# A change to a kernel

A Trainium2 kernel in raw Bass. Each change is traced through the code before it is run; then its result is given, and at the end why.

## The inputs

From the reference program:

~~~python
D_MODEL = 1024
BATCH = 1
SEQ = 256
DEPTH = 1
MLA_HEADS = 8
MLA_NOPE = 64
MLA_ROPE = 32
MLA_V = 64
MLA_QK = MLA_NOPE + MLA_ROPE
MLA_Q_RANK = 256
MLA_KV_RANK = 128
RET_HEADS = 4
RET_DK = 64
RET_DV = 128
CHUNK = 128
Q_BLOCK = 128
D_FF = 4 * D_MODEL
ROPE_BASE = 10000.0
EPS = 1e-5
MLA_WIDTH = MLA_HEADS * MLA_V
RET_WIDTH = RET_HEADS * RET_DV
MIX_WIDTH = MLA_WIDTH + RET_WIDTH
ALPHA = (2.0 * DEPTH) ** 0.25
BETA = (8.0 * DEPTH) ** -0.25
IN_SPLITS = (MLA_Q_RANK, MLA_KV_RANK, MLA_ROPE,
             RET_HEADS * RET_DK, RET_HEADS * RET_DK, RET_WIDTH, RET_WIDTH)
IN_WIDTH = sum(IN_SPLITS)
IN_OFFSETS = tuple(int(v) for v in np.cumsum(IN_SPLITS)[:-1])
N_META = 16
DN_HEADS = 4
DN_HEAD_DIM = 128
DN_WIDTH = DN_HEADS * DN_HEAD_DIM
DN_CONV = 4
DN_CHUNK = 64
SB_HEADS = 8
SB_HEAD_DIM = 64
SB_WIDTH = SB_HEADS * SB_HEAD_DIM
SB_BLOCK = 128
N_BRANCH = 2
IN_COLS = 4 * DN_WIDTH + 2 * DN_HEADS + 3 * SB_WIDTH + N_BRANCH * D_MODEL
COL_DN_V0 = 2 * DN_WIDTH
def setup_inputs(seed=0):
    out = dict(first_inputs(seed))
    for name, value in second_inputs(seed + 1).items():
        if name != "x":
            out[name + "_2"] = value
    return out
def setup_inputs(seed=0):
    import zlib
    import numpy as np
    out = dict(_drawn_inputs(seed))
    spreads = {}
    factors = {'b_ada': 5.507,
     'mla_q_norm': 8.0,
     'w_uq': 5.159,
     'mla_kv_norm': 8.0,
     'ret_gn_g': 8.0,
     'ret_gn_b': 33.669,
     'ln2_b': 2.765,
     'meta_tokens_2': 4.302,
     'b_gate_2': 8.0,
     'dn_a_log_2': 4.862,
     'dn_norm_g_2': 8.0,
     'ln1_b_2': 2.687,
     'router_group_b_2': 28.537,
     'router_expert_b_2': 32.023,
     'ln2_b_2': 2.852}
    for name, (base, spread) in spreads.items():
        noise = np.random.default_rng([zlib.crc32(name.encode()), seed]).standard_normal(out[name].shape)
        drawn = base * np.exp(spread * noise) if base else spread * noise
        out[name] = __import__('jax').numpy.asarray(drawn.astype(out[name].dtype))
    for name, factor in factors.items():
        out[name] = (out[name] * factor).astype(out[name].dtype)
    return out
~~~

## The kernel

This version passes the check below. Parts that the changes do not touch are left out, as marked.

~~~python
from collections import namedtuple
from contextlib import ExitStack
import numpy as np
import concourse.bass as bass
from concourse import mybir
ALU = mybir.AluOpType
ACT = mybir.ActivationFunctionType
AX = mybir.AxisListType.X
F32 = mybir.dt.float32
I32 = mybir.dt.int32
P = 128
DM = 1024
KD = DM // P
T = 2
NT = T * P
# ... lines 16 to 18 left out
QR, KVR, ROPE = 256, 128, 32
MH, NOPE, MV = 8, 64, 64
QK = NOPE + ROPE
RH, RDK, RDV = 4, 64, 128
# ... lines 23 to 26 left out
META = 16
L2 = META + NT
DH, DD = 4, 128
SH, SD = 8, 64
# ... lines 31 to 95 left out
def const_array():
# ... lines 97 to 99 left out
    def put(name, a):
        o, k = CONST[name]
        c[:, o:o + k] = a
# ... lines 103 to 106 left out
    sc = RDK ** -0.5
    put("decay", np.concatenate([np.where(f >= p, np.exp(lg[h] * np.maximum(f - p, 0)), 0.0) * sc
                                 for h in (0, 2, 1, 3)], 1))
    put("xi", np.concatenate([np.exp(lg[2 * a + p // 64] * (f + 1.0)) for a in range(2)], 1))
    put("zeta", np.exp(lg[None, :] * (P - 1 - p)) * sc)
# ... lines 112 to 122 stand in the diff
    put("neg", -1.0)
    put("tie", np.arange(8, 0, -1)[None, :])
    put("eye32", p % 32 == np.arange(32)[None, :])
    put("iota", np.arange(1, 3 * P + 1)[None, :])
# ... lines 127 to 137 left out
def build(nc, IN, out):
    ctx = ExitStack()
    with ctx:
# ... lines 141 to 154 left out
        S = namedtuple("Semaphores", names)(*[ctx.enter_context(nc.semaphore("s_" + n)) for n in names])
        landed = [S.landed0, S.landed1, S.landed2, S.landed3, S.landed4, S.landed5, S.landed6, S.landed7,
                  S.landed8, S.landed9]
        psum = ctx.enter_context(nc.psum_tensor("psum", [P, 8, 512], F32))
# ... lines 159 to 161 left out
        rowB = sb("rowB", [P, 2, 2, DM])
# ... lines 163 to 172 left out
        def V(name, a=0, b=None):
            o, k = COLS[name]
            return col[:, o + a:o + (k if b is None else b)]
        def arena(off, *shape):
            n = int(np.prod(shape))
            assert off + n <= SCR, (off, n)
            a = scr[:, off:off + n]
            if len(shape) == 2:
                return a.rearrange("p (a b) -> p a b", b=shape[1])
            if len(shape) == 3:
                return a.rearrange("p (a b c) -> p a b c", b=shape[1], c=shape[2])
            return a
# ... lines 185 to 247 left out
        cv = arena(3300, 12, L2)
# ... lines 249 to 251 left out
        M = [arena(10276 + 1088 * n, 1088) for n in range(7)]
        vb = arena(0, 3, 512)
        kdec = arena(1536, 3, 512)
        kbe = arena(17892, 3, 512)
        sqr = arena(0, 8, L2)
        nrm = arena(10276, 8, L2)
        sm2 = sb("sm2", [P, 400])
# ... lines 259 to 262 left out
        dN = sm2[:, 112:124].rearrange("p (t n) -> p t n", t=3)
        edN = sm2[:, 124:136].rearrange("p (t n) -> p t n", t=3)
        bed = sm2[:, 136:148].rearrange("p (t n) -> p t n", t=3)
        kdN = sm2[:, 148:160].rearrange("p (t n) -> p t n", t=3)
        alog = sm2[:, 160:164]
# ... lines 268 to 274 stand in the diff
        baT = arena(17892, L2)[0:8]
        epsq, epsk = sm2[:, 380:381], sm2[:, 381:382]
        b_ = lambda n: psum[:, n, :]
# ... lines 278 to 317 left out
        def tok(t):
            return slice(0, META) if t == 2 else slice(META + t * P, META + (t + 1) * P)
        CHUNKS = (slice(0, 64), slice(64, P))
        def prob(m, p):
            return m[:, p * P:(p + 1) * P] if p < 8 else m[0:META, 1024 + (p - 8) * META:1024 + (p - 7) * META]
        def bank_prob(b, p, mb, mo=0):
            if p < 8:
                return psum[:, b + p // 4, (p % 4) * P:(p % 4 + 1) * P]
            return psum[0:META, mb, mo + (p - 8) * META:mo + (p - 7) * META]
        x8 = lambda m: m[:, 0:1024].rearrange("p (n w) -> p n w", w=P)
        m4 = lambda m: m[0:META, 1024:1088].rearrange("p (n w) -> p n w", w=META)
        two = lambda b: psum[:, b:b + 2, :].rearrange("p b (n w) -> p (b n) w", w=P)
        mt4 = lambda b, o=0: psum[0:META, b, o:o + 64].rearrange("p (n w) -> p n w", w=META)
        mask8 = lambda c: C(c).unsqueeze(1).broadcast_to([P, 8, P])
        mask4 = lambda c: C(c)[0:META, 0:META].unsqueeze(1).broadcast_to([META, 4, META])
        M0, M1, M2, M3, M4, M5, M6 = M
        St = [M5[:, 0:512], M5[:, 512:1024]]
# ... lines 335 to 350 stand in the diff
                eng.wait_ge(S.g2_mm, EARLY)
            elif i % 4 == 3:
                eng.wait_ge(S.used, AT["dn_z"] + i // 4 + 1)
            else:
                eng.wait_ge(S.g2_mm, side_before + 3 * (i // 4) + i % 4 + 1)
        def pe_side(pe, mm, i):
            n = AT["dn_z"] + i // 4
            if i % 4 == 0:
                landed_wait(pe, n)
            earlier = [j for j in range(i) if SIDE_BANK[j] == SIDE_BANK[i]]
            if earlier:
                pe.wait_ge(S.side_ev, earlier[-1] + 1)
            w = ring_at(n).rearrange("p (k n) -> p k n", k=KD)
            o = psum[:, SIDE_BANK[i], 0:NT]
            for k in range(KD):
                if i < 4:
                    last = mm(o, hT[:, k, tok(i // 2)], w[:, k, (i % 2) * NT:(i % 2 + 1) * NT],
                              start=(k == 0), stop=(k == KD - 1))
                else:
                    last = mm(o, w[:, k, (i % 4) * P:(i % 4 + 1) * P], hT[:, k, META:L2],
                              start=(k == 0), stop=(k == KD - 1))
            last.then_inc(S.used if i % 4 == 3 else S.g2_mm, 1)
        def act_side(act, i):
            side_wait(act, i)
            o = psum[:, SIDE_BANK[i], 0:NT]
# ... lines 376 to 382 stand in the diff
            transposes(4, 0, 1)
            landed_wait(pe, AT["sb_qkv"] + 2)
            w = ring_at(AT["sb_qkv"] + 2).rearrange("p (k n) -> p k n", k=KD)
# ... lines 386 to 442 left out
            for t, b in enumerate((3, 7, 4)):
                if t == 0:
                    pe.wait_ge(S.side_ev, 1)
# ... lines 446 to 451 left out
            pe.wait_ge(S.side_ev, 4)
# ... lines 453 to 459 left out
            pe.wait_ge(S.side_ev, 5)
            for p in range(12):
                t, h = p // 4, p % 4
                kT_ = cv[:, 4 + h, tok(t)]
# ... lines 464 to 473 stand in the diff
            pe.wait_ge(S.ab, 1)
            for p in range(12):
                last = tr(bank_prob(0, p, 2), prob(M2, p), C("ident") if p < 8 else C("ident")[0:META, 0:META])
            last.then_inc(S.gram, 1)
            pe_side(pe, mm, 8)
            def product(count, b, mb, mo, lhsT, rhs):
                for p in range(count):
                    o = bank_prob(b, p, mb, mo)
                    if rhs is None:
                        last = tr(o, prob(lhsT, p), C("ident"))
                    elif p < 8:
                        for d in CHUNKS:
                            last = mm(o[d, d], prob(lhsT, p)[d, d], prob(rhs, p)[d, d], start=True, stop=True)
                    else:
                        last = mm(o, prob(lhsT, p), prob(rhs, p), start=True, stop=True)
                last.then_inc(S.rd_mm, 1)
            pe.wait_ge(S.rd_v, 1)
            product(12, 0, 2, 0, M4, M2)
            pe.wait_ge(S.side_ev, 7)
            product(12, 3, 5, 0, M2, M4)
            pe_side(pe, mm, 9)
            pe.wait_ge(S.rd_v, 2)
            product(12, 0, 2, 0, M1, M6)
            pe.wait_ge(S.rd_a, 1)
            product(12, 3, 5, 0, M5, M1)
            pe.wait_ge(S.side_ev, 10)
            product(12, 6, 5, 64, M1, M5)
            pe.wait_ge(S.rd_v, 3)
            pe.wait_ge(S.rd_a, 2)
            product(12, 0, 2, 0, M2, M6)
            pe.wait_ge(S.rd_a, 3)
            product(12, 3, 5, 0, M4, M2)
            pe_side(pe, mm, 10)
            pe.wait_ge(S.rd_v, 4)
            pe.wait_ge(S.rd_a, 4)
            product(12, 0, 2, 0, M1, M6)
            pe_side(pe, mm, 11)
            pe.wait_ge(S.rd_v, 5)
            product(8, 0, 2, 0, M3, M6)
            pe.wait_ge(S.side_ev, 12)
            product(8, 6, 5, 64, M6, M3)
            product(8, 2, 5, 0, M6, None)
            pe.wait_ge(S.rd_v, 6)
            pe.wait_ge(S.rd_a, 5)
            product(8, 4, 5, 0, M2, M1)
# ... lines 519 to 552 stand in the diff
                        r = slice(64 * (h % 2), 64 * (h % 2) + 64)
                        q = sbT[r, h // 2, META:L2]
                        k = sbT[r, 4 + h // 2, :]
                        if c == 0:
                            mm(zk_at(h)[:, 0:NT], k[:, tok(0)], q, start=True, stop=False, skip_group_check=True)
                        else:
                            mm(zk_at(h)[:, NT:384], k[:, tok(1)], q[:, P:NT], start=False, stop=False,
                               skip_group_check=True).then_inc(S.z1, 1)
            def z_meta(g):
                for j in range(4):
                    h = 4 * g + j
                    r = slice(64 * (h % 2), 64 * (h % 2) + 64)
                    last = mm(psum[32 * j:32 * j + 32, 4, 0:NT], sbT[r, 4 + h // 2, 0:32], sbT[r, h // 2, META:L2],
                              start=True, stop=False, skip_group_check=True)
                last.then_inc(S.z1, 1)
            def z_sums(g):
                neg = C("neg").broadcast_to([P, P])
                pe.wait_ge(S.zm, 5 * g + 5)
                for c in range(3):
                    for j in range(4):
                        h = 4 * g + j
                        me = psum[32 * j:32 * j + 32, 4, 0:NT]
                        if c == 0:
                            r = slice(32 * j, 32 * j + META)
                            last = mm(me[0:META], C("ntri")[r, r], lkm[g][r, :], start=False, stop=False,
                                      skip_group_check=True)
                        elif c == 1:
                            last = mm(me, neg[:, 0:32], lk[h][:, 0:NT], start=False, stop=False, skip_group_check=True)
                        else:
                            last = mm(me[:, P:NT], neg[:, 0:32], lk[h][:, NT:384], start=False, stop=True,
                                      skip_group_check=True)
                last.then_inc(S.za, 1)
                for j in range(4):
# ... lines 586 to 590 left out
                    mm(k1, C("ntri"), l1, start=False, stop=True, skip_group_check=True).then_inc(S.za, 1)
            def z_out(h0):
                g = h0 // 4
                if h0 % 4 == 0:
                    pe.wait_ge(S.zw, 5 * g + 5)
# ... lines 596 to 599 left out
                for c in range(3):
                    for h in (h0, h0 + 1):
# ... lines 602 to 605 left out
                        if c == 0:
                            last = mm(o, sbv[:, 0, f], lk[h][:, 0:NT], start=True, stop=False)
                        elif c == 1:
                            m = slice(32 * j, 32 * j + META)
                            last = mm(o, sbvm[m, g, :], lkm[g][m, :], start=False, stop=False)
# ... lines 611 to 651 stand in the diff
                    last = mm(o, w[:, k, m * P:(m + 1) * P], src[:, k, :], start=(k == 0), stop=(k == 3))
                last.then_inc(S.br_mm if m < KD - 1 else S.used, 1)
# ... lines 654 to 675 stand in the diff
            delta_branch(1)
            z_out(2)
            delta_branch(2)
# ... lines 679 to 687 left out
            landed_wait(pe, AT["branch"] + 1)
# ... lines 689 to 692 left out
        def act_second(act, link, ln_sqrt, act_hT):
            sc = nc.scalar
            act.wait_ge(S.g2_mm, 1)
            sc.copy(sbv[:, 0, :], b_(6)).then_inc(S.g2_ev, 1)
# ... lines 697 to 701 left out
            sc.activation(t2, t4, ACT.Exp, scale=-1.0).then_inc(S.ex01, 1)
            def evac(g):
                group_wait(act, g)
                b = psum[:, g % 4, :]
                if g < 12:
                    ins = sc.copy(raw[:, g, 3:3 + L2], b[:, 0:L2])
                elif g < 20:
                    ins = sc.activation(sbT[:, g - 12, :], b[:, 0:L2], ACT.Copy, scale=SD ** -0.5 if g < 16 else 1.0)
                elif g < 21:
                    ins = sc.copy(sbv[:, 1, :], b)
                else:
                    ins = sc.copy(sbvm[:, :, :].rearrange("p a d -> p (a d)"), b[:, 0:P])
                ins.then_inc(S.g2_ev, 1)
            def norm_roots(first):
                for i in range(first, first + 4):
                    act.wait_ge(S.nsq, i + 1)
                    q = i < 4
                    sc.activation(nrm[:, i, :], psum[:, 4 + i % 4, 0:L2], ACT.Sqrt, bias=epsq if q else epsk,
                                  scale=float(DD) if q else 1.0).then_inc(S.nr, 1)
            for g in range(len(GROUPS)):
                evac(g)
                if g >= 3 and g - 3 < 12:
                    act.wait_ge(S.conv, g - 2)
                    sc.activation(cv[:, g - 3, :], cv[:, g - 3, :], ACT.Silu).then_inc(S.cvs, 1)
                if g == 14:
                    act.wait_ge(S.cvs, 8)
                    sc.activation(sqr[:, :, :], cv[:, 0:8, :], ACT.Square).then_inc(S.sq, 1)
# ... lines 729 to 741 left out
            sc.activation(kdN, kdN, ACT.Exp).then_inc(S.ex01, 1)
            for i in range(2, 9):
                act_side(act, i)
            def evac2(n, dst, b, mo=0, meta=False):
                act.wait_ge(S.rd_mm, n)
                last = sc.copy(dst[:, 0:1024], psum[:, b:b + 2, :].rearrange("p a b -> p (a b)"))
                if meta:
                    last = sc.copy(dst[0:META, 1024:1088], psum[0:META, 5, mo:mo + 64])
                last.then_inc(S.rd_a, 1)
            evac2(2, M5, 3, 0, True)
            act_side(act, 9)
            act.wait_ge(S.rd_mm, 4)
            sc.copy(M2[:, 0:1024], psum[:, 3:5, :].rearrange("p a b -> p (a b)"))
            act.wait_ge(S.rd_mm, 5)
            sc.copy(M2[0:META, 1024:1088], psum[0:META, 5, 0:64]).then_inc(S.rd_a, 1)
            evac2(5, M4, 6, 64, True)
            evac2(7, M1, 3, 0, True)
# ... lines 759 to 779 stand in the diff
            def weights(g):
                act.wait_ge(S.za, 5 * g + 1)
                sc.activation(lkm[g], psum[:, 4, 0:NT], ACT.Exp).then_inc(S.zw, 1)
                for j in range(4):
# ... lines 784 to 794 stand in the diff
                for k in range(4 * t, KD):
                    last = sc.activation(hT[:, k, tok(t)], psum[:, 2 * t + k // 4, (k % 4) * P:(k % 4 + 1) * P],
                                         ACT.Identity, bias=V("b3", k, k + 1), scale=V("g3", k, k + 1))
                last.then_inc(S.hT if t else S.hT0, 1)
            act_experts(act, link, ln_sqrt)
        def dve_second(dve, v, link, chain, residual, normalise, to_hT, proj_wait):
# ... lines 801 to 827 left out
            for i in range(12):
                dve.wait_ge(S.g2_ev, i + 2)
                link(v.tensor_scalar(cv[:, i, :], raw[:, i, 0:L2], V("conv", 4 * i, 4 * i + 1), None, ALU.mult))
                for j in range(1, 4):
                    ins = v.scalar_tensor_tensor(cv[:, i, :], raw[:, i, j:j + L2], V("conv", 4 * i + j, 4 * i + j + 1),
# ... lines 833 to 835 left out
                ins.then_inc(S.conv, 1)
# ... lines 837 to 839 left out
                last = v.tensor_scalar(prob(M2, p), C("ucum")[r, 0:(META if t == 2 else P)], gdn[r, t, h:h + 1], None,
                                       ALU.mult)
# ... lines 842 to 855 left out
            for t in range(T):
                d = dN[:, t, :].unsqueeze(2).broadcast_to([P, 4, P])
                v.tensor_tensor(M4[:, 512 * t:512 * t + 512].rearrange("p (n w) -> p n w", w=P),
                                b_(4 + t).rearrange("p (n w) -> p n w", w=P), d, ALU.subtract)
            link(v.tensor_tensor(m4(M4), psum[0:META, 6, 0:64].rearrange("p (n w) -> p n w", w=META),
                                 dN[0:META, 2, :].unsqueeze(2).broadcast_to([META, 4, META]), ALU.subtract))
            for r, a, b in ((slice(0, P), 0, 1024), (slice(0, META), 1024, 1088)):
# ... lines 863 to 877 stand in the diff
                r = slice(0, META) if t == 2 else slice(0, P)
                n = META if t == 2 else P
                v.tensor_tensor(vb[r, t, :].rearrange("p (h d) -> p h d", d=P),
# ... lines 881 to 901 left out
            v.tensor_tensor(x8(M3), x8(M1), mask8("off16"), ALU.mult)
            v.tensor_tensor(x8(M2), x8(M1), mask8("m16"), ALU.mult)
            v.tensor_tensor(m4(M2), m4(M1), mask4("m16"), ALU.mult).then_inc(S.ab, 1)
# ... lines 905 to 913 left out
            v.tensor_tensor(m4(M6), mt4(2), mask4("ident"), ALU.add).then_inc(S.rd_v, 1)
            dve.wait_ge(S.rd_mm, 1)
            v.tensor_copy(M1[:, 0:1024], psum[:, 0:2, :].rearrange("p a b -> p (a b)"))
            v.tensor_copy(M1[0:META, 1024:1088], psum[0:META, 2, 0:64]).then_inc(S.rd_v, 1)
            for r, n in ((1, 3), (2, 6), (3, 8)):
                dve.wait_ge(S.rd_mm, n)
                v.tensor_tensor(x8(M6), two(0), x8(M6), ALU.add)
                v.tensor_tensor(m4(M6), mt4(2), m4(M6), ALU.add).then_inc(S.rd_v, 1)
                if r == 2:
                    dve.wait_ge(S.side_ev, 4)
                    v.tensor_tensor(zN[:, :, :].rearrange("p t (h d) -> p (t h) d", d=P),
                                    zN[:, :, :].rearrange("p t (h d) -> p (t h) d", d=P),
                                    dnG.unsqueeze(1).broadcast_to([P, 8, P]), ALU.mult)
# ... lines 927 to 941 stand in the diff
            def clamp(g, j):
                dve.wait_ge(S.z1, 5 * g + j + 1)
                x, z = (lk[4 * g + j], zk_at(4 * g + j)) if j < 4 else (lkm[g], psum[:, 4, 0:NT])
                v.tensor_scalar(x, z, 80.0, None, ALU.min).then_inc(S.zc, 1)
            def keep(g, j):
                dve.wait_ge(S.zl, 5 * g + j + 1)
                if j < 4:
                    x = lk[4 * g + j]
                    link(v.tensor_tensor(x, x, zk_at(4 * g + j), ALU.max))
                    v.tensor_tensor(diag(x), diag(x), mul2, ALU.mult).then_inc(S.zm, 1)
                else:
                    v.tensor_tensor(lkm[g], lkm[g], psum[:, 4, 0:NT], ALU.max).then_inc(S.zm, 1)
            def mask(g, j):
                dve.wait_ge(S.za, 5 * g + j + 2)
                z = diag(zk_at(4 * g + j))
                v.tensor_tensor(z, z, add2, ALU.add).then_inc(S.zk, 1)
            def square_sums(t):
                for i in range(4 * t, 4 * t + 4):
                    last = v.tensor_tensor_reduce(M2[:, i * P:(i + 1) * P], M1[:, i * P:(i + 1) * P],
# ... lines 961 to 995 stand in the diff
                                              ALU.mult, ALU.mult)
            last.then_inc(S.on, 1)
            def branch_wait(i, m):
                if m < KD - 1:
                    dve.wait_ge(S.br_mm, i * (KD - 1) + m + 1)
                else:
# ... lines 1002 to 1020 stand in the diff
            delta_branch_out(1)
            keep(1, 2)
# ... lines 1023 to 1027 left out
            for j in range(4):
                mask(1, j)
            delta_branch_out(4)
            delta_branch_out(5)
# ... lines 1032 to 1037 stand in the diff
                                gat[:, 8 + 2 * q:10 + 2 * q, :], ALU.mult).then_inc(S.mg, 1)
                dve.wait_ge(S.mg, KD + q + 1)
                v.tensor_tensor(mrg[:, 2 * q:2 * q + 2, :], mrg[:, 2 * q:2 * q + 2, :], mtmp[:, q % 2],
# ... lines 1041 to 1126 left out
        LATE = 6
# ... lines 1128 to 1362 left out
        def gains_out(act, q):
            act.wait_ge(S.gains, q + 1)
            nc.scalar.copy(last_row[q], b_(3)).then_inc(S.gains_v, 1)
# ... lines 1366 to 1368 left out
        def act_gathered(act):
            def gathered(p):
                act.wait_ge(S.xg, p + 1)
                nc.scalar.copy(xg[p % 2][:, 0:4, :].rearrange("p k n -> p (k n)"), b_(0)).then_inc(S.xgv, 1)
# ... lines 1373 to 1391 left out
        def act_dense(act):
            act.wait_ge(S.hrow, 32)
            for s, e in enumerate(TURNS):
# ... lines 1395 to 1397 left out
                nc.scalar.copy(combB[:, e % 2, :], psum[:, 2 * (e % 2), 0:NT]).then_inc(S.cB_ev, 1)
# ... lines 1399 to 1528 left out
        def dve_gathered(dve, v, residual, choice_weights):
            steps = [0]
            def step(ins):
                steps[0] += 1
                ins.then_inc(S.entries, 1)
# ... lines 1534 to 1776 left out
        def _(pool):
            chain = [0]
            def link(ins):
                chain[0] += 1
                ins.then_inc(S.pool, 1)
# ... lines 1782 to 1812 left out
            pool.dma_start(sm2[:, 160:168], IN["dn_rows"].partition_broadcast(P)).then_inc(S.in_dn, 16)
# ... lines 1814 to 1841 left out
        def _(pe):
# ... lines 1843 to 2002 left out
            for part in range(2):
# ... lines 2004 to 2006 left out
                last.then_inc(S.sc, 1)
# ... lines 2008 to 2011 left out
            last.then_inc(S.sc, 1)
# ... lines 2013 to 2124 left out
        def _(act):
            chain = [0]
            def link(ins):
                chain[0] += 1
                ins.then_inc(S.act, 1)
                act.wait_ge(S.act, chain[0])
            def ln_sqrt(i, t):
                act.wait_ge(S.ln_v, ln_count(i, t))
                nc.scalar.activation(sd[:, t:t + 1], mv[:, t, 1:2], ACT.Sqrt, bias=epsc).then_inc(S.ln_s, 1)
# ... lines 2134 to 2148 left out
            nc.scalar.activation(csil, V("c"), ACT.Silu).then_inc(S.silu_c, 1)
            for t in range(T):
                act.wait_ge(S.xn_tr, tr_count(1, t))
                for half in range(2):
                    ins = nc.scalar.copy(hT[:, 4 * half:4 * half + 4, tok(t)],
                                         b_(2 * t + half).rearrange("p (k n) -> p k n", n=P))
            link(ins)
            def modulate(k):
                act.wait_ge(S.mod1, k + 1)
                nc.scalar.activation(hT[:, k, META:L2], hT[:, k, META:L2], ACT.Identity, bias=B1[:, k:k + 1],
                                     scale=A1[:, k:k + 1]).then_inc(S.hk, 1)
# ... lines 2160 to 2162 left out
            nc.scalar.activation(sd[0:META, 0:1], mv[0:META, 0, 1:2], ACT.Sqrt, bias=epsc[0:META]).then_inc(S.meta_s, 1)
# ... lines 2164 to 2169 left out
            nc.scalar.copy(rqk[:, 1, :], b_(3)).then_inc(S.pj_ev_a, 1)
            act.wait_ge(S.pj_mm, 4)
            nc.scalar.copy(pj[:, 1, :], psum[:, 1, 0:416]).then_inc(S.pj_ev_a, 1)
            act.wait_ge(S.pj_ev_a, 2)
            act.wait_ge(S.pj_ev_v, 2)
            for t in range(T):
                nc.scalar.activation(Sb[:, 2 * t, :], pj[:, t, 0:QR], ACT.Square, accum_out=ssq[:, t:t + 1])
                ins = nc.scalar.activation(Sb[:, 2 * t + 1, 0:KVR], pj[:, t, QR:QR + KVR], ACT.Square,
# ... lines 2178 to 2180 left out
            nc.scalar.activation(rq[:, 2:4], ssq[:, 2:4], ACT.Sqrt, bias=epsc, scale=1.0 / KVR).then_inc(S.rms_sq, 1)
            act.wait_ge(S.pj_mm, 6)
            nc.scalar.copy(rv[:, 1, :], b_(5)).then_inc(S.pj_ev_a, 1)
            act.wait_ge(S.rqk_tr, 1)
            for a in range(2):
                nc.scalar.copy(rqT[:, 2 * a:2 * a + 2, :], b_(2 + a)).then_inc(S.rqkT, 1)
            act.wait_ge(S.rqk_tr, 2)
            for k in range(KD):
                last = nc.scalar.activation(hT[:, k, 0:META], psum[:, 5, k * META:(k + 1) * META], ACT.Identity,
                                            bias=V("be", k, k + 1), scale=V("ge", k, k + 1))
# ... lines 2191 to 2196 left out
            nc.scalar.copy(rSt[:, :, :], psum[:, 4, 0:256]).then_inc(S.rS, 1)
# ... lines 2198 to 2220 left out
            for i, (buf, first, n) in enumerate(((Sb, 8, 0), (Sb, 8, 4), (S0, 0, 0))):
                act.wait_ge(S.nm, i + 1)
                for h in range(n, n + 4 if i < 2 else MH):
                    last = nc.scalar.activation(buf[:, h, :], buf[:, h, :], ACT.Exp, scale=-1.0,
                                                bias=nmax[:, first + h:first + h + 1],
# ... lines 2226 to 2259 left out
        def _(dve):
# ... lines 2261 to 2403 left out
            scale = QK ** -0.5
            mask = C("causal").unsqueeze(1).broadcast_to([P, 4, P])
# ... lines 2406 to 2545 left out
def lay_out(i):
# ... lines 2547 to 2592 left out
    colsrc = dict(g0="ln_in_g", b0="ln_in_b", g1="ln1_g", b1="ln1_b", ge="ln_emb_g_2", be="ln_emb_b_2",
                  g3="ln1_g_2", b3="ln1_b_2", b_ada="b_ada", qg="mla_q_norm", kvg="mla_kv_norm",
                  b_gate="b_gate_2", c="c")
# ... lines 2596 to 2634 left out
~~~

## The check

Each version is built for the chip and then run in the instruction-level simulator with its race detector on. The run must end, and the outputs must be finite and agree with the reference within bounds. A version can fail by a data race, a semaphore race, a deadlock, NaN or inf, wrong values, a read of memory that it has not written, or a refusal by the build. The simulator fills memory that was never written with NaN and refuses most reads of bytes that still belong to an earlier tile.

## Change 1, to the kernel above

~~~diff
--- before.py
+++ after.py
@@ -112,11 +112,11 @@
     put("inv", 10000.0 ** (-np.arange(RDK // 2)[None, :] / (RDK // 2)) * np.ones((P, 1)))
     same = (p // 64) == (f // 64)
     same16 = (p // 16) == (f // 16)
-    put("ucum", (p <= f) & same)
+    put("ucum", p <= f)
     put("strict", (f < p) & same)
     put("m16", np.where((f < p) & same16, -1.0, 0.0))
-    put("off16", (f < p) & same & ~same16)
-    put("causT", (f >= p) & same)
+    put("off16", (f < p) & ~same16)
+    put("causT", f >= p)
     put("sbmul", p < f)
     put("sbadd", np.where(p < f, 0.0, NEG))
     put("ntri", np.where(p >= f, -1.0, 0.0))
@@ -268,7 +268,7 @@
         dtb = sm2[:, 164:168]
         ealog = sm2[:, 168:172]
         t1, t2, t3, t4 = (sm2[:, 172 + 12 * n:184 + 12 * n].rearrange("p (t n) -> p t n", t=3) for n in range(4))
-        cdc = sm2[:, 220:236].rearrange("p (n c) -> p n c", c=2)
+        cdc = sm2[:, 220:228]
         oss = sm2[:, 236:244]
         orn = sm2[:, 244:252]
         dnG = sm2[:, 252:380]
@@ -335,16 +335,19 @@
         zN = gnB
         oT = arena(10276, 4, NT)
         ZB = (1, 2, 5, 6)
-        lk = [arena(16804 + 384 * h, 384) for h in range(4)] + [arena(3300 + 384 * h, 384) for h in range(4)]
-        lkm = [arena(18340, NT), arena(4836, NT)]
+        lk = [arena(4388 + 384 * h, 384) for h in range(4)] + [arena(16804 + 384 * h, 384) for h in range(4)]
+        lkm = [arena(5924, NT), arena(18340, NT)]
+        LOW, HIGH = CHUNKS
+        T1n, Yc = M1[LOW, 0:512], M1[LOW, 512:1024]
         def zk_at(h):
             return psum[:, ZB[h % 4], 0:384]
         osT = arena(10276 + 5 * 1088, 4, NT)
         gat = rowB[:, :, :, :].rearrange("p a b d -> p (a b d)").rearrange("p (g n) -> p g n", n=NT)
         mrg = arena(0, 8, NT)
         mtmp = arena(12452, 2, 2, NT)
-        SIDE_BANK = [7, 2, 0, 1, 5, 6, 3, 7, 6, 7, 6, 7, 6, 7, 6, 7, 2, 0, 5, 6]
+        SIDE_BANK = [7, 2, 0, 1, 5, 6, 3, 7, 6, 7, 6, 7, 6, 7, 6, 7, 3, 7, 3, 3]
         N_SIDE = 4 + 2 * KD
+        RAW_FROM = 16
         side_before = EARLY - 1 + sum(not ends_chunk(g) for g in range(len(GROUPS)))
         def side_wait(eng, i):
             if i == 0:
@@ -376,7 +379,8 @@
             if i < 4:
                 ins = nc.scalar.activation(zN[:, i // 2, (i % 2) * NT:(i % 2 + 1) * NT], o, ACT.Silu)
             else:
-                ins = nc.scalar.activation(gat[:, i - 4, :], o, ACT.Sigmoid, bias=V("b_gate", i - 4, i - 3))
+                ins = nc.scalar.activation(gat[:, i - 4, :], o, ACT.Sigmoid if i < RAW_FROM else ACT.Identity,
+                                           bias=V("b_gate", i - 4, i - 3))
             ins.then_inc(S.side_ev, 1)
         def pe_second(pe, mm, transposes, out_proj, keep_warm):
             tr = nc.tensor.transpose
@@ -464,10 +468,8 @@
                 if p >= 8:
                     mm(bank_prob(0, p, 2), kT_, kT_, start=True, stop=True)
                     continue
-                qT_ = cv[:, h, tok(t)]
-                for rhs, b, mb in ((kT_, 0, 2), (qT_, 4, 6)):
-                    for d in CHUNKS:
-                        last = mm(bank_prob(b, p, mb)[d, d], kT_[:, d], rhs[:, d], start=True, stop=True)
+                mm(bank_prob(0, p, 2), kT_, kT_, start=True, stop=True)
+                mm(bank_prob(4, p, 6), kT_, cv[:, h, tok(t)], start=True, stop=True)
             mm(bank_prob(0, 11, 2), kT_, kT_, start=True, stop=True).then_inc(S.gram, 1)
             pe_side(pe, mm, 6)
             pe_side(pe, mm, 7)
@@ -519,34 +521,37 @@
             pe_side(pe, mm, 12)
             pe.wait_ge(S.rd_v, 7)
             pe.wait_ge(S.rd_a, 6)
-            product(8, 0, 2, 0, M3, M4)
+            product(8, 0, 2, 0, M2, M4)
+            for h in range(DH):
+                last = mm(psum[0:META, 5, h * P:(h + 1) * P], prob(M6, 8 + h), vb[0:META, 2, h * P:(h + 1) * P],
+                          start=True, stop=True)
+            last.then_inc(S.u_mm, 1)
             pe_side(pe, mm, 13)
             pe.wait_ge(S.rd_v, 8)
             pe.wait_ge(S.rd_a, 7)
             product(8, 0, 2, 0, M5, M4)
-            pe_side(pe, mm, 14)
-            pe.wait_ge(S.rd_v, 9)
-            for p in range(12):
-                t, h = p // 4, p % 4
-                rows_ = slice(0, META) if t == 2 else slice(0, P)
-                o = psum[0:META, 5, h * P:(h + 1) * P] if t == 2 else bank_prob(0, p, 2)
-                if p >= 8:
-                    last = mm(o, prob(M6, p), vb[rows_, t, h * P:(h + 1) * P], start=True, stop=True)
-                    continue
-                for d in CHUNKS:
-                    mm(o[d, :], prob(M6, p)[d, d], vb[d, t, h * P:(h + 1) * P], start=True, stop=True)
-                for d in CHUNKS:
-                    mm(psum[:, 3 + d.start // 64, 64 * p:64 * p + 64], kbe[d, t, h * P:(h + 1) * P], prob(M6, p)[d, d],
-                       start=True, stop=True)
-            last.then_inc(S.u_mm, 1)
-            pe_side(pe, mm, 15)
+            for p in range(8):
+                last = mm(psum[LOW, 3, 64 * p:64 * p + 64], prob(M4, p)[LOW, LOW], prob(M5, p)[LOW, LOW],
+                          start=True, stop=True)
+            last.then_inc(S.rd_mm, 1)
             pe.wait_ge(S.uv, 1)
             for h in range(DH):
-                last = mm(psum[:, 1, h * P:(h + 1) * P], kdec[0:META, 2, h * P:(h + 1) * P],
+                last = mm(psum[:, 2, h * P:(h + 1) * P], kdec[0:META, 2, h * P:(h + 1) * P],
                           M2[0:META, h * P:(h + 1) * P], start=True, stop=True)
             last.then_inc(S.s_mm, 1)
-            for i in range(16, N_SIDE):
-                pe_side(pe, mm, i)
+            pe_side(pe, mm, 14)
+            pe.wait_ge(S.rd_a, 8)
+            for p in range(8):
+                last = mm(psum[LOW, 4, 64 * p:64 * p + 64], prob(M3, p)[HIGH, LOW], prob(M6, p)[HIGH, HIGH],
+                          start=True, stop=True)
+            last.then_inc(S.rd_mm, 1)
+            pe_side(pe, mm, 15)
+            pe.wait_ge(S.rd_a, 9)
+            pe.wait_ge(S.rd_v, 10)
+            for p in range(8):
+                f = slice(64 * p, 64 * p + 64)
+                last = mm(psum[LOW, 3, f], T1n[:, f], Yc[:, f], start=True, stop=True)
+            last.then_inc(S.rd_mm, 1)
             def z_scores(h0):
                 for c in range(2):
                     for h in (h0, h0 + 1):
@@ -611,41 +616,57 @@
                         else:
                             last = mm(o[:, P:NT], sbv[:, 1, f], lk[h][:, NT:384], start=False, stop=True)
                 last.then_inc(S.zo, 1)
-            pe.wait_ge(S.rd_a, 8)
-            for i in range(4):
-                t, c = i // 2, i % 2
-                r = slice(64 * c, 64 * c + 64)
-                pe.wait_ge(S.sv, i + 1)
-                if i == 0:
-                    pe.wait_ge(S.side_ev, 18)
+            pe.wait_ge(S.sv, 1)
+            pe.wait_ge(S.side_ev, 15)
+            z_scores(0)
+            z_scores(2)
+            z_meta(0)
+            def w_rows(t, bank):
                 for h in range(DH):
-                    p = 4 * t + h
-                    last = mm(psum[r, 0, h * P:(h + 1) * P], M3[:, 512 * c + 64 * p:512 * c + 64 * p + 64],
-                              St[i % 2][:, h * P:(h + 1) * P], start=True, stop=True)
+                    last = mm(psum[:, bank, h * P:(h + 1) * P], kbe[:, t, h * P:(h + 1) * P], prob(M6, 4 * t + h),
+                              start=True, stop=True)
+                last.then_inc(S.u_mm, 1)
+            def u_rows(t, bank):
+                for h in range(DH):
+                    mm(psum[:, bank, h * P:(h + 1) * P], prob(M6, 4 * t + h), vb[:, t, h * P:(h + 1) * P],
+                       start=(h == 0), stop=False, skip_group_check=True)
+            def new_values(t, bank):
+                for h in range(DH):
+                    last = mm(psum[:, bank, h * P:(h + 1) * P], prob(M3, 4 * t + h), St[t][:, h * P:(h + 1) * P],
+                              start=False, stop=(h == DH - 1), skip_group_check=True)
                 last.then_inc(S.vn_mm, 1)
-                if i == 0:
-                    z_scores(0)
-                elif i == 1:
-                    pe.wait_ge(S.side_ev, N_SIDE)
-                    z_scores(2)
-                    z_meta(0)
-                pe.wait_ge(S.vn_v, i + 1)
-                vnew = M4[:, 512 * t:512 * t + 512]
-                if i < 3:
-                    for h in range(DH):
-                        last = mm(psum[:, 7, h * P:(h + 1) * P], kdec[r, t, h * P:(h + 1) * P],
-                                  vnew[r, h * P:(h + 1) * P], start=True, stop=True)
-                    last.then_inc(S.s_mm, 1)
-                if i == 2:
-                    pe.wait_ge(S.o_v, 1)
+            def out_state(t, bank):
                 for h in range(DH):
-                    p = 4 * t + h
-                    o = psum[r, 3, h * P:(h + 1) * P]
-                    mm(o, cv[:, h, META + i * 64:META + i * 64 + 64], St[i % 2][:, h * P:(h + 1) * P],
-                       start=True, stop=False)
-                    last = mm(o, M0[r, p * P + 64 * c:p * P + 64 * c + 64], vnew[r, h * P:(h + 1) * P],
-                              start=False, stop=True)
+                    mm(psum[:, bank, h * P:(h + 1) * P], cv[:, h, tok(t)], St[t][:, h * P:(h + 1) * P],
+                       start=(h == 0), stop=False, skip_group_check=True)
+            def out_inner(t, bank):
+                for h in range(DH):
+                    last = mm(psum[:, bank, h * P:(h + 1) * P], prob(M0, 4 * t + h),
+                              M4[:, 512 * t + h * P:512 * t + (h + 1) * P],
+                              start=False, stop=(h == DH - 1), skip_group_check=True)
                 last.then_inc(S.o_mm, 1)
+            pe.wait_ge(S.rd_v, 11)
+            w_rows(0, 3)
+            pe.wait_ge(S.side_ev, 16)
+            w_rows(1, 7)
+            u_rows(0, 0)
+            pe.wait_ge(S.rd_a, 10)
+            new_values(0, 0)
+            u_rows(1, 3)
+            pe.wait_ge(S.rd_a, 11)
+            out_state(0, 7)
+            pe.wait_ge(S.vn_v, 1)
+            for h in range(DH):
+                last = mm(psum[:, 0, h * P:(h + 1) * P], kdec[:, 0, h * P:(h + 1) * P], M4[:, h * P:(h + 1) * P],
+                          start=True, stop=True)
+            last.then_inc(S.s_mm, 1)
+            out_inner(0, 7)
+            pe.wait_ge(S.sv, 2)
+            new_values(1, 3)
+            out_state(1, 0)
+            pe.wait_ge(S.vn_v, 2)
+            out_inner(1, 0)
+            pe_side(pe, mm, 16)
             def branch(i, m, o, src):
                 w = ring_at(AT["branch"] + i).rearrange("p (k n) -> p k n", k=4)
                 for k in range(4):
@@ -654,22 +675,28 @@
             def delta_branch(m):
                 if m == 0:
                     landed_wait(pe, AT["branch"])
-                    pe.wait_ge(S.o_v, 2)
+                if m == 1:
+                    pe.wait_ge(S.side_ev, N_SIDE)
                 if m >= 2:
                     pe.wait_ge(S.mg, m - 1)
-                branch(0, m, psum[:, 3 if m % 2 == 0 else 7, 0:NT], oT)
+                branch(0, m, psum[:, 7 if m % 2 == 0 else 3, 0:NT], oT)
             z_sums(0)
+            pe.wait_ge(S.o_v, 1)
+            pe_side(pe, mm, 17)
+            pe.wait_ge(S.zw, 3)
+            z_scores(4)
+            pe.wait_ge(S.zw, 5)
+            z_scores(6)
+            z_meta(1)
+            pe_side(pe, mm, 18)
             pe.wait_ge(S.on, 1)
+            pe.wait_ge(S.side_ev, 18)
             for h in range(DH):
                 for t in range(T):
                     last = tr(psum[:, (0, 7)[h // 2], (h % 2) * NT + t * P:(h % 2) * NT + (t + 1) * P],
                               M1[:, 512 * t + h * P:512 * t + (h + 1) * P], C("ident"))
             last.then_inc(S.on_tr, 1)
-            pe.wait_ge(S.zw, 3)
-            z_scores(4)
-            pe.wait_ge(S.zw, 5)
-            z_scores(6)
-            z_meta(1)
+            pe_side(pe, mm, 19)
             pe.wait_ge(S.orv, 1)
             delta_branch(0)
             z_out(0)
@@ -759,21 +786,30 @@
             act_side(act, 10)
             act_side(act, 11)
             evac2(10, M1, 6)
-            evac2(12, M3, 4)
+            evac2(12, M2, 4)
             evac2(11, M5, 2)
-            for i in (12, 13, 14):
-                act_side(act, i)
-            act.wait_ge(S.u_mm, 1)
-            sc.copy(M3[:, 0:1024], psum[:, 3:5, :].rearrange("p a b -> p (a b)")).then_inc(S.rd_a, 1)
-            for i in (15, 16, 17, 18):
-                act_side(act, i)
-            act_side(act, 19)
+            act_side(act, 12)
+            act_side(act, 13)
+            act.wait_ge(S.rd_mm, 14)
+            sc.copy(x8(M6)[HIGH, :, HIGH], two(0)[HIGH, :, HIGH]).then_inc(S.rd_a, 1)
+            act.wait_ge(S.rd_mm, 15)
+            sc.activation(T1n, psum[LOW, 3, :], ACT.Copy, scale=-1.0).then_inc(S.rd_a, 1)
+            act_side(act, 14)
+            act_side(act, 15)
+            def w_evac(t, bank):
+                act.wait_ge(S.u_mm, 2 + t)
+                sc.activation(M3[:, 512 * t:512 * t + 512], b_(bank), ACT.Copy, scale=-1.0).then_inc(S.rd_a, 1)
             def log_keep(g):
                 for j in range(5):
                     x = lk[4 * g + j] if j < 4 else lkm[g]
                     act.wait_ge(S.zc, 5 * g + j + 1)
                     last = sc.activation(x, x, ACT.Exp)
+                    if g == 0 and j == 3:
+                        w_evac(0, 3)
+                        w_evac(1, 7)
                 link(last)
+                if g == 1:
+                    act_side(act, 18)
                 for j in range(5):
                     x = lk[4 * g + j] if j < 4 else lkm[g]
                     sc.activation(x, x, ACT.Ln, bias=1.0).then_inc(S.zl, 1)
@@ -784,11 +820,17 @@
                     act.wait_ge(S.zk, 4 * g + j + 1)
                     sc.activation(lk[4 * g + j], zk_at(4 * g + j), ACT.Exp).then_inc(S.zw, 1)
             log_keep(0)
+            act_side(act, 16)
             act.wait_ge(S.os, 1)
             sc.activation(orn, oss, ACT.Sqrt, bias=epsk, scale=1.0 / DD).then_inc(S.os, 1)
             weights(0)
+            act_side(act, 17)
             log_keep(1)
+            act_side(act, 19)
             weights(1)
+            act.wait_ge(S.side_ev, N_SIDE)
+            late = gat[:, RAW_FROM - 4:2 * KD, :]
+            sc.activation(late, late, ACT.Sigmoid).then_inc(S.side_ev, 1)
             for t in range(T):
                 ln_sqrt(5, t)
                 act.wait_ge(S.xn_tr, tr_count(4, t))
@@ -863,15 +905,13 @@
                 v.tensor_scalar(M0[r, a:b], M4[r, a:b], 0.0, None, ALU.min)
                 v.tensor_scalar(M1[r, a:b], M4[r, a:b], 0.0, None, ALU.max)
             flat = psum[:, 4:6, :].rearrange("p a b -> p (a b)")
-            for c in range(2):
-                r = slice(64 * c, 64 * c + 64)
-                v.tensor_tensor(kdN[r, 0:2, :], flat[r, 64 * c + 63:1024:P].rearrange("p (t h) -> p t h", t=2),
-                                dN[r, 0:2, :], ALU.subtract)
+            v.tensor_tensor(kdN[:, 0:2, :], flat[:, P - 1:1024:P].rearrange("p (t h) -> p t h", t=2),
+                            dN[:, 0:2, :], ALU.subtract)
             v.tensor_tensor(kdN[0:META, 2, :], psum[0:META, 6, META - 1:64:META], dN[0:META, 2, :],
                             ALU.subtract).then_inc(S.E01, 1)
             dve.wait_ge(S.ex01, 2)
             v.tensor_tensor(x8(M0), x8(M0), mask8("causT"), ALU.mult)
-            v.tensor_copy(cdc[:, :, :].rearrange("p n c -> p (n c)"), M5[:, 63:1024:64])
+            v.tensor_copy(cdc, M5[:, P - 1:1024:P])
             link(v.tensor_tensor(bed, beta, edN, ALU.mult))
             dve.wait_ge(S.kvn_tr, 1)
             for t, b in enumerate((3, 7, 4)):
@@ -927,15 +967,21 @@
             dve.wait_ge(S.rd_mm, 9)
             v.tensor_copy(M2[:, 0:1024], psum[:, 0:2, :].rearrange("p a b -> p (a b)")).then_inc(S.rd_v, 1)
             v.scalar_tensor_tensor(x8(M4), two(0), -1.0, mask8("ident"), ALU.mult, ALU.add).then_inc(S.rd_v, 1)
+            dve.wait_ge(S.rd_mm, 11)
+            v.memset(x8(M6)[HIGH, :, LOW], 0.0)
             dve.wait_ge(S.rd_mm, 13)
             v.tensor_tensor(x8(M4), two(0), x8(M4), ALU.add).then_inc(S.rd_v, 1)
+            dve.wait_ge(S.u_mm, 1)
+            v.tensor_copy(M2[0:META, 0:512], psum[0:META, 5, :]).then_inc(S.uv, 1)
             dve.wait_ge(S.rd_mm, 14)
-            v.tensor_copy(x8(M6), two(0)).then_inc(S.rd_v, 1)
-            dve.wait_ge(S.u_mm, 1)
-            v.tensor_copy(M1[:, 0:1024], psum[:, 0:2, :].rearrange("p a b -> p (a b)"))
-            v.tensor_copy(M2[0:META, 0:512], psum[0:META, 5, :]).then_inc(S.uv, 1)
+            v.tensor_copy(x8(M6)[LOW, :, LOW], two(0)[LOW, :, LOW]).then_inc(S.rd_v, 1)
             dve.wait_ge(S.s_mm, 1)
-            v.tensor_copy(St[0], b_(1)).then_inc(S.sv, 1)
+            v.tensor_copy(St[0], b_(2)).then_inc(S.sv, 1)
+            dve.wait_ge(S.rd_mm, 16)
+            v.tensor_copy(Yc, psum[LOW, 4, :]).then_inc(S.rd_v, 1)
+            dve.wait_ge(S.rd_mm, 17)
+            v.tensor_copy(x8(M6)[LOW, :, HIGH], psum[LOW, 3, :].rearrange("p (n w) -> p n w", w=64))\
+                .then_inc(S.rd_v, 1)
             diag = lambda a: a.rearrange("p (n w) -> p n w", w=P)[:, 0:3:2, :]
             mul2 = C("sbmul").unsqueeze(1).broadcast_to([P, 2, P])
             add2 = C("sbadd").unsqueeze(1).broadcast_to([P, 2, P])
@@ -961,35 +1007,33 @@
                                                   M1[:, i * P:(i + 1) * P], 1.0, 0.0, ALU.mult, ALU.add,
                                                   oss[:, i:i + 1])
                 return last
-            for i in range(4):
-                t, c = i // 2, i % 2
-                r = slice(64 * c, 64 * c + 64)
-                f = slice(512 * t, 512 * t + 512)
-                dve.wait_ge(S.vn_mm, i + 1)
-                v.tensor_tensor(M4[r, f], M1[r, f], psum[r, 0, :], ALU.subtract).then_inc(S.vn_v, 1)
-                if i < 3:
-                    if i >= 1:
-                        dve.wait_ge(S.o_mm, i)
-                    dve.wait_ge(S.sv, i + 1)
-                    dve.wait_ge(S.s_mm, i + 2)
-                    for h in range(DH):
-                        d = slice(h * P, (h + 1) * P)
-                        last = v.scalar_tensor_tensor(St[(i + 1) % 2][:, d], St[i % 2][:, d],
-                                                      cdc[:, 4 * t + h, c:c + 1], psum[:, 7, d],
-                                                      ALU.mult, ALU.add)
-                    last.then_inc(S.sv, 1)
-                for j in ((0, 1), (2, 3, 4), (), ())[i]:
-                    clamp(0, j)
-                for j in ((), (), (0, 1), (2, 3, 4))[i]:
-                    keep(0, j)
-                if c == 1:
-                    dve.wait_ge(S.o_mm, i + 1)
-                    v.tensor_copy(M1[:, f], b_(3)).then_inc(S.o_v, 1)
+            for j in range(5):
+                clamp(0, j)
+            dve.wait_ge(S.vn_mm, 1)
+            v.tensor_copy(M4[:, 0:512], b_(0)).then_inc(S.vn_v, 1)
+            keep(0, 0)
+            dve.wait_ge(S.s_mm, 2)
+            for h in range(DH):
+                d = slice(h * P, (h + 1) * P)
+                last = v.scalar_tensor_tensor(St[1][:, d], St[0][:, d], cdc[:, h:h + 1], psum[:, 0, d],
+                                              ALU.mult, ALU.add)
+            last.then_inc(S.sv, 1)
+            keep(0, 1)
+            dve.wait_ge(S.vn_mm, 2)
+            v.tensor_copy(M4[:, 512:1024], b_(3)).then_inc(S.vn_v, 1)
+            keep(0, 2)
+            keep(0, 3)
+            keep(0, 4)
+            for t, bank in enumerate((7, 0)):
+                dve.wait_ge(S.o_mm, t + 1)
+                v.tensor_copy(M1[:, 512 * t:512 * t + 512], b_(bank)).then_inc(S.o_v, 1)
             dve.wait_ge(S.o_v, 2)
             link(square_sums(0))
             square_sums(1).then_inc(S.os, 1)
             dve.wait_ge(S.os, 2)
             link(v.reciprocal(orn, orn))
+            for j in range(4):
+                mask(0, j)
             for i in range(8):
                 last = v.scalar_tensor_tensor(M1[:, i * P:(i + 1) * P], M1[:, i * P:(i + 1) * P], orn[:, i:i + 1],
                                               zN[:, :, :].rearrange("p t w -> p (t w)")[:, i * P:(i + 1) * P],
@@ -1002,19 +1046,17 @@
                     dve.wait_ge(S.used, AT["branch"] + i + 1)
             def delta_branch_out(m):
                 branch_wait(0, m)
-                v.tensor_tensor(mrg[:, m, :], psum[:, 3 if m % 2 == 0 else 7, 0:NT], gat[:, m, :], ALU.mult)\
+                v.tensor_tensor(mrg[:, m, :], psum[:, 7 if m % 2 == 0 else 3, 0:NT], gat[:, m, :], ALU.mult)\
                     .then_inc(S.mg, 1)
             def z_evac(g):
                 dve.wait_ge(S.zo, 2 * g + 2)
                 v.tensor_copy(osT[:, 2 * g:2 * g + 2, :], b_(0).rearrange("p (a b) -> p a b", a=2)).then_inc(S.zov, 1)
-            for j in range(4):
-                mask(0, j)
+            for j in range(5):
+                clamp(1, j)
             dve.wait_ge(S.on_tr, 1)
             v.tensor_copy(oT[:, 0:2, :], b_(0).rearrange("p (a b) -> p a b", a=2))
             v.tensor_copy(oT[:, 2:4, :], b_(7).rearrange("p (a b) -> p a b", a=2)).then_inc(S.orv, 1)
-            dve.wait_ge(S.side_ev, N_SIDE)
-            for j in range(5):
-                clamp(1, j)
+            dve.wait_ge(S.side_ev, 4 + KD)
             delta_branch_out(0)
             keep(1, 0)
             keep(1, 1)
@@ -1032,6 +1074,7 @@
             delta_branch_out(6)
             z_evac(1)
             delta_branch_out(7)
+            dve.wait_ge(S.side_ev, N_SIDE + 1)
             for q in range(4):
                 branch_wait(1, 2 * q + 1)
                 v.tensor_tensor(mtmp[:, q % 2], b_(ZB[q]).rearrange("p (a b) -> p a b", a=2),
~~~

### Trace

1. The diff, hunk by hunk.
- Constants: `ucum`, `off16` and `causT` lose `same`. `strict` and `m16` stay.
- `cdc` shrinks to `sm2[:, 220:228]`.
- `lk`/`lkm` swap arenas: group 0 to 4388..6180, group 1 to 16804..18596. `T1n` and `Yc` are halves of `M1[LOW]`. SIDE_BANK 16..19 become 3, 7, 3, 3. `RAW_FROM = 16` selects Identity for late gates.
- PE: full 128 gram; product 13 reads M2; new rd_mm 15, 16, 17; state loop over two 128-token chunks in banks 0, 3, 7; sides 16..19 move later.
- ACT: evac 12 into M2, half copy of M6, `T1n`, `w_evac`, later sides, late Sigmoid.
- DVE: kdN/cdc over 128, M6 assembly, new state sequence, masks moved earlier, waits 4+KD and N_SIDE+1.

2. Constants. Cumulative gates now run over 128 tokens, so `M5[:, P-1:1024:P]` takes columns 127, 255, ..., 1023: 8 values, matching [P,8]. `kdN` uses the same columns. Exponents are clipped by min/max against 0, so the longer span cannot overflow M0 or M1. M3 = M1*`off16` now keeps block [HIGH,LOW]. Whether M1 was masked by `strict` earlier sits in omitted lines. The old `off16` carried its own `(f < p) & same`, which gives no sign of a previous mask.

3. Arena. cv is 3300 + 272g. cv[4] starts at 3300+1088 = 4388, exactly lk[0]; `out_state` reads only cv[0..3], ending at 4388. The printed PE reads of cv[4..7] are gram products, before z1 on PE's in-order matmuls, and clamp waits on z1. Group 1 covers M6 (16804..17892) and part of kbe. Its first write, `clamp(1, 0)`, waits z1 ≥ 6, issued after every w_rows/u_rows. osT ends at 16740 and mtmp at 13476, so neither touches it.

4. Block inverse. Product 14 is M5^T M4, the transposed diagonal inverse. Product 15 with `M4[LOW,LOW]`, `M5[LOW,LOW]` is its transpose, T11, and `T1n` is -T11. Product 16 takes A21 and M6[HIGH,HIGH] = T22^T and gives A21^T T22^T. Product 17 gives -T11^T A21^T T22^T, which is the upper right block of T^T. It lands in M6[LOW,HIGH], and M6[HIGH,LOW] is set to 0. The algebra closes. Does A21 survive? `evac2(12, M2, 4)` no longer writes M3, and `w_evac` waits u_mm 2, behind product 16.

5. Counts. rd_a: M5 1, M2 2, M4 3, M1 4, M1 5, M2 6, M5 7, M6 half 8, T1n 9, w 10 and 11. rd_v: 1 and 2, rounds 3..5, M2 6, M4 7 and 8, M6 LOW 9, Yc 10, M6 upper right 11. PE waits 7/6, 8/7, rd_a 8, 9/10, rd_v 11, rd_a 10 and 11 match. M2 is rewritten by evac 12 only after product 12 read it. The M6 memset waits rd_mm 11, after the full transpose.

6. Do ACT and DVE collide in banks 0-1 after rd_mm 14? ACT reads `[HIGH, :, HIGH]`, DVE `[LOW, :, LOW]`: partitions 64-127 and 0-63. The Trainium skill's PSUM page says different 32-partition quadrants of a bank may be accessed together. No overlap.

7. Other banks.
- Meta u in bank 5 follows rd_a 6. Product 15 in bank 3 follows rd_a 7, as does s_mm in bank 2.
- Product 16 in bank 4 is after evac 12. Product 17 reuses bank 3 after rd_a 9.
- The z scores need bank 1 (rd_a 8 and rd_v 10), 2 (sv 1), 5 (uv 1), 6 (side_ev 15) and 4 (rd_v 10). All are waited.
- w_rows(0,3) waits rd_v 11; w_rows(1,7) waits side_ev 16.

8. Accumulation. `u_rows(0, 0)` has start on h=0 only. By the skill's PSUM page that clears the whole bank's bits over the written quadrants. h=1..3 then overwrite and `new_values` adds -wS. Bank 3 for t=1 sees nothing between `u_rows(1, 3)`, issued after rd_a 10, and `new_values(1, 3)`. Bank 7 gets out_state after rd_a 11 and out_inner after vn_v 1. Bank 0 goes u/new, vn_v 1, s_mm 2, sv 2, out_state(1): each reuse is behind DVE's read.

9. DVE reads St[0] for St[1] with the old `sv` wait gone. Is its own write complete? PE waited sv 1 before z_scores, and DVE waits z1 and vn_mm 1, so completion is carried round. M4 writes follow vn_mm, after product 15. M1's o copies follow o_mm, after product 17 read T1n and Yc. `dve.wait_ge(S.o_v, 2)` remains before the squares.

10. Deadlock, group 0. DVE clamps 0..4 need z1 1..5, issued first. ACT's j=3 `w_evac` needs u_mm 2 and 3; w_rows(1) needs side_ev 16, already given by `act_side(act, 15)`. Neither needs keep. Then zl 1, keep(0,0), sv 2, vn_mm 2, keep(0,1..4), z_sums at zm 5. o_mm 2 is issued before it. ACT side 16, os 1 and weights(0) get their masks after the reciprocal. No cycle.

11. Deadlock, group 1. PE: side 17 after o_v 1, zw 3, zw 5, z_meta, side 18 (earlier index 16, side_ev 17), on 1, side_ev 18, transposes, side 19 (side_ev 19). ACT: weights(0), side 17, Exps from clamp(1), side 18, Lns, side 19. DVE issues clamp(1) after `on`, before `on_tr`. Side 19 needs side 18's evacuation, which needs only zc 10. Orders agree.

12. Late branch banks. delta_branch(0) uses 7 after orv 1. delta_branch(1) uses 3 after side_ev 20. Later m waits mg m-1, the previous user of its bank: m=2 needs mg 1, m=7 needs mg 6. DVE banks use the same parity.

13. Gates. side_wait for 16, 17, 18 gives side_before+13, +14, +15; for 19 `used` AT+5. PE increments in that order and before the branch chunks, so ring order holds. `late` is gat[12:16], sigmoided after side_ev 20 on ACT's own completions. DVE reads gat 8..15 only after N_SIDE+1 = 21, and gat 0..7 at 12. Table choice does not alter values.

14. Legality. T1n and Yc both start at partition 0. Product 16 has both inputs at partition 64 and output at 0, a permitted row/column tile. w_evac writes fp32 SBUF. `St[1]` takes a [P,1] scalar `cdc[:, h:h+1]`. Nothing to refuse.

15. Weighing. No fault follows from the printed lines. Residual risk is in omitted lines: a `strict` mask on M1, or a wait on old vn_mm/sv/o_mm totals. The riskiest new access is the split assembly of M6, read whole by `w_rows(0, 3)`; it is closed by `pe.wait_ge(S.rd_v, 11)` with rd_a 8 waited before. The forecast is a pass.

Verdict before the run: it passes the check (chance of passing: 79 in 100).

### Result

The version passed the check. It also gave the right result on a Trainium2 chip.

## Why change 1 passed

A near version failed with a data race:

~~~text
RaceCondition: Single-core race (core 0)
READ(rowB) without proper synchronization with prior op WRITE(rowB) which is Activation instruction #265, but this READ is only synchronized with Activation instructions through #259.
Prior Instruction I-6526 : ACT Activation wait:S[s_side_ev]>=20 out=[dt.float32@rowB_set+512:[[4096, 128], [1, 3584]]] in=[dt.float32@rowB_set+512:[[4096, 128], [1, 3584]], 0, 1, 0] func=ActivationFunctionType.Sigmoid  update:S[s_side_ev]++1
[cut]
~~~

From that version to this one:

~~~diff
--- before.py
+++ after.py
@@ -348,5 +348,5 @@
         SIDE_BANK = [7, 2, 0, 1, 5, 6, 3, 7, 6, 7, 6, 7, 6, 7, 6, 7, 3, 7, 3, 3]
         N_SIDE = 4 + 2 * KD
-        LATE = 16
+        RAW_FROM = 16
         side_before = EARLY - 1 + sum(not ends_chunk(g) for g in range(len(GROUPS)))
         def side_wait(eng, i):
@@ -380,5 +380,5 @@
                 ins = nc.scalar.activation(zN[:, i // 2, (i % 2) * NT:(i % 2 + 1) * NT], o, ACT.Silu)
             else:
-                ins = nc.scalar.activation(gat[:, i - 4, :], o, ACT.Sigmoid if i < LATE else ACT.Identity,
+                ins = nc.scalar.activation(gat[:, i - 4, :], o, ACT.Sigmoid if i < RAW_FROM else ACT.Identity,
                                            bias=V("b_gate", i - 4, i - 3))
             ins.then_inc(S.side_ev, 1)
@@ -830,5 +830,5 @@
             weights(1)
             act.wait_ge(S.side_ev, N_SIDE)
-            late = gat[:, LATE - 4:2 * KD, :]
+            late = gat[:, RAW_FROM - 4:2 * KD, :]
             sc.activation(late, late, ACT.Sigmoid).then_inc(S.side_ev, 1)
             for t in range(T):
~~~

The late gates are where this could most easily break. `act_side` and `act_second` look names up when called, and `LATE = 6` is bound further down in `build`, at the same indentation. The near version's `LATE = 16` was therefore likely already 6 when those bodies ran.

The message fits. Its Sigmoid starts at `rowB_set+512` and covers 3584 elements: 2 × 256 and 14 × 256. That is `gat[:, 2:16, :]`, not `gat[:, 12:16, :]`. The instruction waits for side_ev 20. In DVE, `delta_branch_out` reads `gat[:, m, :]` for m 0 to 7 after `dve.wait_ge(S.side_ev, 4 + KD)`, which is 12, and `branch_wait(0, m)`, with no wait for 21. Gates 4 to 7 were thus being rewritten with nothing ordering the reads. The message does not name the reader; a `delta_branch_out` read with m ≥ 4 is likely.

`RAW_FROM = 16` is not rebound in any printed line. Sides 4 to 15 now get their Sigmoid directly, and the in-place one covers gates 12 to 15. Gates 8 to 15 are read only after `dve.wait_ge(S.side_ev, N_SIDE + 1)`, which is 21.

The deciding rule is Python's late lookup of closure names, seen in the code; the message supplies the offsets.

The trace in hindsight. Step 13 decided it: gates 12 to 15 behind 21, gates 0 to 7 behind 12, both right. It did not ask whether the name could be rebound, and step 15 named the M6 assembly as the riskiest access instead.

Step 10 is false in "sv 2, vn_mm 2, keep(0,1..4)": `keep(0, 1)` precedes `dve.wait_ge(S.vn_mm, 2)`, and only keeps 2 to 4 follow. No cycle results.

Step 11 is false in "which needs only zc 10": `act_side(act, 18)` also waits for g2_mm to reach side_before + 15, which PE's side 18 supplies.

Steps 2 and 15 left the earlier mask on M1 and unseen waits on the old totals to omitted lines. The pass settles both for these inputs.

To carry over. When a change adds a constant to a long builder function whose nested functions run later, search the whole enclosing scope for another binding of that name, then compute the slice from the value at call time and compare it with the consumers' waits.
